# A change to a kernel

A Trainium2 kernel in raw Bass. Each change is traced through the code before it is run; then its result is given, and at the end why.

## The inputs

From the reference program:

~~~python
D_MODEL = 1024
BATCH = 1
SEQ = 512
DEPTH = 2
DEC_BATCH = 8
DEC_SEQ = 1
PAST_LEN = 2048
PAGE_SIZE = 128
PLE_DIM = 256
N_MIXERS = 2
N_A = (DEPTH + 1) // 2
N_B = DEPTH // 2
EPS = 1e-6
ML_HEADS = 4
ML_DV = D_MODEL // ML_HEADS
ML_DK = ML_DV // 2
ML_CHUNK = 64
ML_HK = ML_HEADS * ML_DK
ML_IN = 2 * ML_HK + 2 * D_MODEL + 2 * ML_HEADS
FORGET_BIAS = 3.0
SW_HEADS = 16
SW_KV_HEADS = 4
SW_HD = D_MODEL // SW_HEADS
SW_GROUP = SW_HEADS // SW_KV_HEADS
WINDOW = 128
SW_BLOCK = WINDOW
SW_IN = (SW_HEADS + 2 * SW_KV_HEADS) * SW_HD
ROPE_THETA = 10000.0
D_FF = 2816
CONV_W = 3
kernel_name = "hybrid_mlstm_swa_convffn_decode_step"
_drawn_inputs = setup_inputs
def setup_inputs(seed: int = 0) -> dict:
    key = jax.random.key(seed)
    ks = iter(jax.random.split(key, 32))
    def nrm(shape, scale=1.0):
        return jax.random.normal(next(ks), shape, jnp.float32) * scale
    nbuf = min(WINDOW, PAST_LEN)
    D = D_MODEL
    return {
        "x_prompt": nrm((BATCH, SEQ, D)),
        "x_sample": nrm((DEC_BATCH, DEC_SEQ, D)),
        "p_prompt": nrm((DEPTH, BATCH, SEQ, PLE_DIM)),
        "p_sample": nrm((DEPTH, DEC_BATCH, DEC_SEQ, PLE_DIM)),
        "state_mlstm_C": nrm((N_A, DEC_BATCH, ML_HEADS, ML_DK, ML_DV)),
        "state_mlstm_n": nrm((N_A, DEC_BATCH, ML_HEADS, ML_DK)),
        "state_mlstm_m": nrm((N_A, DEC_BATCH, ML_HEADS)),
        "cache_swa_k": nrm((N_B, DEC_BATCH, nbuf, SW_KV_HEADS, SW_HD)),
        "cache_swa_v": nrm((N_B, DEC_BATCH, nbuf, SW_KV_HEADS, SW_HD)),
        "state_conv": nrm((DEPTH, DEC_BATCH, CONV_W - 1, 2 * D_FF)),
        "g_pre_mix": 1.0 + nrm((DEPTH, D), 0.02),
        "g_post_mix": 1.0 + nrm((DEPTH, D), 0.02),
        "g_pre_ffn": 1.0 + nrm((DEPTH, D), 0.02),
        "g_post_ffn": 1.0 + nrm((DEPTH, D), 0.02),
        "g_ple": 1.0 + nrm((DEPTH, D), 0.02),
        "ml_w_in": nrm((N_A, D, ML_IN), D ** -0.5),
        "ml_b_gate": nrm((N_A, 2 * ML_HEADS), 0.1) + jnp.repeat(jnp.array([0.0, FORGET_BIAS], jnp.float32), ML_HEADS),
        "ml_w_out": nrm((N_A, D, D), D ** -0.5),
        "sw_w_in": nrm((N_B, D, SW_IN), D ** -0.5),
        "sw_sinks": nrm((N_B, SW_HEADS), 0.5),
        "sw_w_out": nrm((N_B, SW_HEADS * SW_HD, D), (SW_HEADS * SW_HD) ** -0.5),
        "ffn_w_up": nrm((DEPTH, D, 2 * D_FF), D ** -0.5),
        "ffn_conv_w": nrm((DEPTH, CONV_W, 2 * D_FF), CONV_W ** -0.5),
        "ffn_conv_b": nrm((DEPTH, 2 * D_FF), 0.02),
        "ffn_w_down": nrm((DEPTH, D_FF, D), D_FF ** -0.5),
        "ple_w_proj": nrm((DEPTH, PLE_DIM, D), PLE_DIM ** -0.5),
        "ple_w_gate": nrm((DEPTH, D, D), D ** -0.5),
    }
def setup_inputs(seed=0):
    import zlib
    import numpy as np
    out = dict(_drawn_inputs(seed))
    spreads = {}
    factors = {'g_post_ffn': 3.377, 'g_ple': 200.0, 'sw_sinks': 8.0}
    for name, (base, spread) in spreads.items():
        noise = np.random.default_rng([zlib.crc32(name.encode()), seed]).standard_normal(out[name].shape)
        drawn = base * np.exp(spread * noise) if base else spread * noise
        out[name] = __import__('jax').numpy.asarray(drawn.astype(out[name].dtype))
    for name, factor in factors.items():
        out[name] = (out[name] * factor).astype(out[name].dtype)
    return out
~~~

## The kernel

This version passes the check below. Parts that the changes do not touch are left out, as marked.

~~~python
from contextlib import ExitStack
import concourse.bass as bass
from concourse import mybir
F32 = mybir.dt.float32
F32R = mybir.dt.float32r
BF16 = mybir.dt.bfloat16
ALU = mybir.AluOpType
ACT = mybir.ActivationFunctionType
AXX = mybir.AxisListType.X
P = 128
D = 1024
KT = D // P
SEQ, DEC = 512, 8
T = SEQ + DEC
HT = T // 2
NL = 2
# ... lines 17 to 19 left out
NB = SEQ // P
# ... lines 21 to 25 left out
FT = 22
UP = 2 * FT
DKH = FT // 2
EKT = 2
KMAX = DKH
# ... lines 31 to 36 left out
SPLIT = 3
# ... lines 38 to 45 left out
NRING, NEXTRA = 3, 5
# ... lines 47 to 71 left out
        _last[_slot] = _c
        _c += 1
READ0, YREAD0, ACC0, SUM, MA0 = {}, {}, {}, {}, {}
_r = _y = _a = _n = _m = 0
# ... lines 76 to 84 stand in the diff
        _m += SPLIT
    if _s == "qkv":
        _a += 1 + KT
    for _h in (0, 1) if _s in ("mout", "sout", "down0", "down1") else (0,) if _s == "qkv" else ():
        _n += 1
        SUM[_s, _h] = _n
XSET = {"kv": 0, "mout": KT, "up0": 2 * KT, "ple0": 4 * KT, "qkv": 6 * KT, "sout": 7 * KT, "up1": 7 * KT + 4 * NB + 1,
        "ple1": 9 * KT + 4 * NB + 1}
SQ0 = {"kv": 0, "up0": KT, "ple0": 3 * KT, "up1": 5 * KT, "ple1": 7 * KT}
ADD0 = {"mout": 0, "down0": 2 * KT, "sout": 4 * KT, "down1": 6 * KT}
# ... lines 95 to 101 stand in the diff
C_SEL = 5 * P
C_THREE = C_SEL + NH * P
C_EYE = C_THREE + DEC
C_ALL = C_EYE + DEC * DEC
SSTEP = 40
STOK = 32 * (NH - 1) + DEC
class Chain:
    def __init__(self, eng, sem):
        self.eng, self.sem, self.n = eng, sem, 0
    def did(self, ins):
        ins.then_inc(self.sem, 1)
        self.n += 1
    def link(self, ins):
        self.did(ins)
        self.eng.wait_ge(self.sem, self.n)
def build(nc, g):
    with ExitStack() as ctx:
        def at(name, shape, offset, dt=F32):
            return nc.alloc_sbuf_tensor_at(name, shape, dt, offset=offset)
        def size(shape, width=4):
# ... lines 122 to 133 left out
        def sem(name):
            return ctx.enter_context(nc.semaphore(name))
# ... lines 136 to 143 left out
        blocks = [KMAX] * NRING + [KT] * NEXTRA
# ... lines 145 to 153 left out
        cg = sb("cg", [P, T])
        cv = sb("cv", [P, T])
        rotated = at("rotated", [P, 2, T], sb.top)
        sq = sb("sq", [P, 2, T])
        acc = sb("acc", [P, T])
        rstd = sb("rstd", [P, T])
# ... lines 160 to 171 left out
        ones = const[:, C_ONES:C_ONES + P]
# ... lines 173 to 179 left out
        sg = [u[:, r, 2:2 + T] for r in range(2)] + [gate_more[:, r, :] for r in range(2)]
# ... lines 181 to 199 left out
        squares_ple = at("squares_ple", [P, 3 * KT // 2, HT], arena)
# ... lines 201 to 285 left out
        sums = psum("sums", [P, 2, 512])
# ... lines 287 to 290 left out
        s_x_tile = [sem(f"x_tile_in{k}") for k in range(3)]
        s_x_mid, s_const_rest = sem("x_middle_in"), sem("const_rest_in")
        s_wg0, s_wg, s_gpart, s_gsum, s_gread = (sem("gate_weights_zero"),
# ... lines 294 to 300 stand in the diff
        s_mm, s_read = sem("chunk_done"), sem("tile_read")
        s_eps, s_h = sem("eps_set"), sem("embedding_added")
        s_xh, s_xr, s_sq, s_squ = sem("x_high"), sem("x_ready"), sem("squared"), sem("squares_summed")
        s_acc, s_ss, s_root, s_rootp = sem("acc_done"), sem("sum_ready"), sem("root_ready"), sem("pre_root_ready")
        s_yr, s_dve, s_act = sem("y_read"), sem("dve_step"), sem("act_step")
# ... lines 306 to 349 left out
        def tokens(q):
            return slice(q * HT, (q + 1) * HT)
# ... lines 352 to 371 left out
        def square(stage, q, k):
            if stage[:2] == "up":
                return squares_up[int(stage[2])][:, KT * q + k, :]
            if q == 0 and k < KT // 2:
                return sg[k // 2][:, tokens(k % 2)]
            return squares_ple[:, KT * q + k - KT // 2, :]
# ... lines 378 to 405 left out
        def turned(gi):
# ... lines 407 to 410 left out
        HALF = KT // 2 * P
# ... lines 412 to 516 left out
        def _(pool):
# ... lines 518 to 594 left out
            for layer in range(NL):
                up, down, ple = f"up{layer}", f"down{layer}", f"ple{layer}"
# ... lines 597 to 614 left out
                if layer == 0:
                    pool.wait_ge(s_mm, CHUNK0["ple0"] + 1 + NEXTRA)
                    nc.gpsimd.memset(qpad[:], 0.0).then_inc(s_qz, 1)
                    for dst, src in ((sinks[:], g.sinks), (cos_t[:], g.cos_t), (sin_t[:], g.sin_t)):
                        pool.dma_start(dst, src).then_inc(s_swc, 16)
# ... lines 620 to 627 left out
                    pool.wait_ge(s_ss, SUM["qkv", 0])
                    nc.gpsimd.memset(acc[:], 0.0).then_inc(s_acc, 1)
# ... lines 630 to 635 left out
        def _(act):
            chain = Chain(act, s_act)
            def high(stage, k):
# ... lines 639 to 641 left out
                nc.scalar.activation(wH[j][:, 0:n], raw[j][:, 0:n], ACT.Copy).then_inc(s_high, 1)
# ... lines 643 to 645 left out
            def root(stage, q, dst):
                act.wait_ge(s_ss, SUM[stage, q])
                nc.scalar.activation(dst[:, tokens(q)], sums[:, q, 0:HT], ACT.Sqrt, bias=eps[:, 0:1],
                                     scale=1.0 / D).then_inc(s_root, 1)
# ... lines 650 to 659 stand in the diff
                                     scale=gains[:, layer, norm, k:k + 1]).then_inc(s_xh, 1)
                nc.scalar.activation(square(stage, q, k), h[:, k, tokens(q)], ACT.Square).then_inc(s_sq, 1)
            def y_unit(stage, y, c, q, layer, norm):
                if stage[:4] == "down":
# ... lines 664 to 675 left out
                if k >= 2:
                    act.wait_ge(s_acc, acc0 + k - 1)
                nc.scalar.activation(sq[:, k % 2, tokens(q)], src, ACT.Square).then_inc(s_yr, 1)
            def first_high(c, half):
                act.wait_ge(s_raw[c] if half else s_raw0[c], 16)
                part = slice(half * HALF, (half + 1) * HALF)
                nc.scalar.activation(wH[c][:, part], raw[c][:, part], ACT.Copy).then_inc(s_high if half else s_high0, 1)
# ... lines 683 to 687 left out
            for k in range(KT):
# ... lines 689 to 700 left out
                nc.scalar.activation(xH[:, k, :], h[:, k, :], ACT.Copy,
                                     scale=gains[:, 0, G_PRE_MIX, k:k + 1]).then_inc(s_xh, 1)
            for k in range(SQA):
                nc.scalar.activation(squares[:, k, :], h[:, k, :], ACT.Square).then_inc(s_sq, 1)
            high("kv", 2)
            act.wait_ge(s_part, 1)
            nc.scalar.activation(gpart[:], sums[:, 0, 0:HT], ACT.Copy).then_inc(s_gpart, 1)
            high("kv", 3)
            act.wait_ge(s_squ, KT)
            nc.scalar.activation(halves(rstd[:]), sums[:, :, 0:HT], ACT.Sqrt, bias=eps[:, 0:1],
                                 scale=1.0 / D).then_inc(s_root, 1)
# ... lines 712 to 746 left out
            def numerators(n):
                for b in range(NB):
                    if b % 2 == 0:
                        act.wait_ge(s_den, 2 * n + b // 2 + 1)
                    nc.scalar.activation(ytok[n % 2][:, b, :], num_bank(b)[:, 0:DV], ACT.Copy,
                                         scale=rden[:, NB * (n % 2) + b:NB * (n % 2) + b + 1]).then_inc(s_nr, 1)
# ... lines 753 to 755 left out
            def x_high(n):
                act.wait_ge(s_afin, n + 2)
                for k in (2 * n, 2 * n + 1):
                    nc.scalar.activation(xH[:, k, :], o_tile(k), ACT.Copy).then_inc(s_xh, 1)
# ... lines 760 to 779 left out
            def feed_forward(layer, mixer, y, beside):
                up, down, pw, ple = f"up{layer}", f"down{layer}", f"pw{layer}", f"ple{layer}"
# ... lines 782 to 806 left out
                y_unit(mixer, y, 5, 1, layer, G_POST_MIX)
                inputs(up, 7, 0, layer, G_PRE_FFN)
                y_unit(mixer, y, 6, 1, layer, G_POST_MIX)
                y_unit(mixer, y, 7, 1, layer, G_POST_MIX)
                root(mixer, 1, cg)
                pre_root(up, 0)
                for k in range(KT):
# ... lines 814 to 820 stand in the diff
                def hid_high(p):
                    act.wait_ge(s_gated, FT * layer + p + 1)
                    nc.scalar.activation(touch[:], eps[:], ACT.Copy)
                    nc.scalar.activation(hidH[:, p, :], cv[:], ACT.Copy).then_inc(s_hh, 1)
                for c in range(UP):
                    if c > SPLIT:
                        high(*ahead(up, c + 2))
                    r, dst = c % 2, (cg, cv)[c % 2]
                    if r:
                        act.wait_ge(s_cc, UP * layer + c)
                        nc.scalar.activation(cg[:], cg[:], ACT.Silu).then_inc(s_silu, 1)
# ... lines 832 to 836 left out
                    nc.scalar.activation(dst[:], u[:, r, 2:], ACT.Identity, bias=taps[:, r, 3:4],
                                         scale=taps[:, r, 2:3]).then_inc(s_ca, 1)
                hid_high(FT - 1)
                for c in range(COUNT[down] - 2):
                    high(down, c + 2)
                    if c == 4:
                        act.wait_ge(s_p, 16 * (layer + 1))
                        nc.scalar.activation(pH[:], pin[:], ACT.Copy).then_inc(s_ph, 1)
                    if c % 2:
                        k = c // 2
                        act.wait_ge(s_mm, CHUNK0[down] + c + 1)
                        src = bank(down, k)[:, :, 0:HT]
                        nc.scalar.activation(halves(y_down[:, k, :]), src, ACT.Copy,
                                             scale=gains[:, layer, G_POST_FFN, k:k + 1])
                        if k >= 2:
                            act.wait_ge(s_acc, ACC0[down] + k)
                        nc.scalar.activation(halves(sq[:, k % 2, :]), src, ACT.Square).then_inc(s_yr, 1)
                high(pw, 0)
                load_sqrt()
                def p_copy(j):
                    for q in range(2):
# ... lines 858 to 861 left out
                        nc.scalar.activation(pwo[:, j, tokens(q)], p_bank(j)[:, q, 0:HT], ACT.Copy).then_inc(s_pwr, 1)
                def ple_input(k, q):
                    inputs(ple, k, q, layer, G_PLE)
                y_unit(down, y_down, KT - 1, 0, layer, G_POST_FFN)
                root(down, 0, cg)
                for k in range(3):
                    ple_input(k, 0)
                high(pw, 1)
# ... lines 870 to 877 stand in the diff
                ple_input(6, 0)
                p_copy(3)
                ple_input(7, 0)
                high(ple, 0)
                p_copy(4)
# ... lines 883 to 902 stand in the diff
                    act.wait_ge(s_read, READ0[ple] + c + 1)
                    nc.scalar.activation(sg[c % 4], sg[c % 4], ACT.Sigmoid).then_inc(s_sig, 1)
                def last_sigmoid():
                    for i, piece in enumerate(PIECES):
                        act.wait_ge(s_read, READ0[ple] + KT + i)
                        nc.scalar.activation(sg[3][:, piece], sg[3][:, piece], ACT.Sigmoid).then_inc(s_sig, 1)
                def next_high(c):
                    if layer + 1 < NL:
                        act.wait_ge(s_h, KT * layer + c + 1)
                        nc.scalar.activation(pxH[:, c, :], h[:, c, :], ACT.Copy,
                                             scale=gains[:, layer + 1, G_PRE_MIX, c:c + 1]).then_inc(s_xh, 1)
                        if c >= 2:
                            act.wait_ge(s_acc, ACC0["qkv"] + c)
                        nc.scalar.activation(sq[:, c % 2, :], h[:, c, :], ACT.Square).then_inc(s_psq, 1)
# ... lines 917 to 980 left out
            for c in range(COUNT["qkv"]):
# ... lines 982 to 991 left out
                if c == 0:
                    act.wait_ge(s_ss, SUM["qkv", 0])
                    nc.scalar.activation(halves(rstd[:]), sums[:, :, 0:HT], ACT.Sqrt, bias=eps[:, 0:1],
                                         scale=1.0 / D).then_inc(s_root, 1)
# ... lines 996 to 1009 left out
        def _(pe):
# ... lines 1011 to 1037 left out
            def free_after(stage, k0):
                r = READ0[stage]
                if stage == "kv":
                    if k0 == SPLIT:
                        pe.wait_ge(s_gread, 1)
                    else:
                        pe.wait_ge(s_read, r + (k0 - 3 if k0 < SPLIT + 3 else k0 - 1))
                elif stage[:2] == "up" or stage[:3] == "ple":
# ... lines 1046 to 1082 stand in the diff
                    j = 2 * (k % 2) + q
                    mm = nc.tensor.matmul(sums[32 * j:32 * j + 32, 0, 0:HT], wg[:, k, :], h[:, k, tokens(q)],
                                          start=(k < 2), stop=(k >= KT - 2), skip_group_check=True)
                return mm
            def first_product(c, k, w, xpart, start=False):
                for q in range(2):
                    nc.tensor.matmul(bank("kv", c)[:, q, 0:HT], w[SLOT[c]][:, k * P:k * P + P], xpart[:, k, tokens(q)],
# ... lines 1090 to 1155 left out
            def memory_query(b):
                pe.wait_ge(s_cnew, b + 1)
                for n in range(NH):
                    mm = nc.tensor.matmul(sums[32 * n:32 * n + DEC, 1, 0:DV], qmask[:, b % 2, n, :],
                                          cring[:, b % 2, n, :], start=b == 0, stop=b == DEC - 1,
                                          skip_group_check=True)
# ... lines 1162 to 1250 left out
            def mixer_units(stage, q, between):
                for k0 in range(KT):
# ... lines 1253 to 1259 left out
                    if n >= 4:
                        pe.wait_ge(s_yr, YREAD0[stage] + n - 3)
# ... lines 1262 to 1278 left out
            def first_half(stage, c, freed, between=lambda k: None):
                weights_ready(CHUNK0[stage] + c)
                pe.wait_ge(*freed)
                out = bank(stage, c)[:, 0, 0:HT]
                for k in range(KT):
                    if c == 0:
                        pe.wait_ge(s_xr, XSET[stage] + k + 1)
                    mm = half_product(CHUNK0[stage] + c, k, X, k, 0, out, k == 0, k == KT - 1)
                    between(k)
                mm.then_inc(s_ma, 1)
            def second_half(stage, c, k0, k1):
                out = bank(stage, c)[:, 1, 0:HT]
                for k in range(k0, k1):
                    if c == 0:
                        pe.wait_ge(s_xr, XSET[stage] + KT + k + 1)
                    mm = half_product(CHUNK0[stage] + c, k, X, k, 1, out, k == 0, k == KT - 1)
                if k1 == KT:
                    mm.then_inc(s_mm, 1)
# ... lines 1297 to 1303 left out
            def feed_forward(layer, mixer, beside):
                up, down, pw, ple = f"up{layer}", f"down{layer}", f"pw{layer}", f"ple{layer}"
                mixer_units(mixer, 0, beside)
                def between(c, k):
                    if (c, k) == (0, 4):
# ... lines 1309 to 1329 stand in the diff
                d0, hid = CHUNK0[down], (hidH, hidL)
                for k0 in range(KT - 1):
                    for part in range(2):
                        c = d0 + 2 * k0 + part
                        if k0 == 0:
                            pe.wait_ge(s_hid, FT * layer + (part + 1) * DKH)
                        weights_ready(c)
                        if part == 0:
                            if k0 < 2:
                                pe.wait_ge(s_read, READ0[up] + UP - 1 + k0)
                            else:
                                pe.wait_ge(s_yr, YREAD0[down] + k0 - 1)
# ... lines 1342 to 1345 left out
                pe.wait_ge(s_yr, YREAD0[down] + KT - 2)
                for q in range(2):
                    out = bank(down, KT - 1)[:, q, 0:HT]
                    for part in range(2):
# ... lines 1350 to 1352 left out
                        for k in range(DKH):
                            mm = half_product(c, k, hid, part * DKH + k, q, out, k == 0 and part == 0,
                                              k == DKH - 1 and part == 1)
                            if q == 1 and part == 0 and k == 4:
                                y_sum(down, 0)
# ... lines 1358 to 1361 left out
                pe.wait_ge(s_pr, layer + 1)
                for j in range(KT):
                    c, jj = CHUNK0[pw] + j // 4, j % 4
# ... lines 1365 to 1395 stand in the diff
                        chunk(ple, c, X)
                    else:
                        last_chunk(ple)
            feed_forward(0, "mout", lambda c: None)
            def turn_values():
                pe.wait_ge(s_read, READ0["qkv"] + 2)
                pe.wait_ge(s_side, KT)
                pe.wait_ge(s_root, ROOT["qkv", 0])
# ... lines 1404 to 1410 left out
            def window_scores(gi):
# ... lines 1412 to 1422 left out
                for e in range(2):
                    for half in range(2):
# ... lines 1425 to 1428 left out
                        nc.tensor.matmul(banks[half][:, e, at0 + 2 * HD - HD * m + k0:at0 + 3 * HD], queries[r, gp, m * P:m * P + P],
                                         qk[r, gp // 2, k0:HD * m + HD], start=e == 0, stop=False,
                                         skip_group_check=True)
# ... lines 1432 to 1504 left out
            def first_chunks():
                def tiles(c, k0, k1):
# ... lines 1507 to 1521 left out
                mm.then_inc(s_ss, 1)
# ... lines 1523 to 1572 left out
        def _(dve):
            chain = Chain(dve, s_dve)
            def low(stage, k):
                c = CHUNK0[stage] + k
                j, n = SLOT[c], depth(c) * P
# ... lines 1578 to 1594 stand in the diff
                nc.vector.scalar_tensor_tensor(out=xL[:, k, tokens(q)], in0=h[:, k, tokens(q)],
                                               scalar=gains[:, layer, norm, k:k + 1],
                                               in1=xH[:, k, tokens(q)].bitcast(F32), op0=ALU.mult, op1=ALU.subtract
                                               ).then_inc(s_xr, 1)
# ... lines 1599 to 1627 left out
            def add_unit(stage, c, q):
                dve.wait_ge(s_yr, YREAD0[stage] + KT * q + c + 1)
                dve.wait_ge(s_acc, ACC0[stage] + 1 + KT * q + c)
                nc.vector.tensor_tensor(acc[:, tokens(q)], acc[:, tokens(q)], sq[:, c % 2, tokens(q)], ALU.add
                                        ).then_inc(s_acc, 1)
            def clear_acc():
                nc.vector.memset(acc[:], 0.0).then_inc(s_acc, 1)
            def first_low(c, half):
                dve.wait_ge(s_high if half else s_high0, c + 1)
                part = slice(half * HALF, (half + 1) * HALF)
# ... lines 1638 to 1654 left out
            for k in range(SQA, KT):
                nc.vector.tensor_tensor(squares[:, k, :], h[:, k, :], h[:, k, :], ALU.mult).then_inc(s_sq, 1)
            dve.wait_ge(s_sq, KT)
            chain.did(nc.vector.tensor_tensor(squares[:, 0:4, :], squares[:, 0:4, :], squares[:, 4:8, :], ALU.add))
            low("kv", 2)
            dve.wait_ge(s_dve, chain.n)
# ... lines 1661 to 1667 stand in the diff
                    dve.wait_ge(s_gsum, 1)
                    nc.vector.scalar_tensor_tensor(out=halves(cg[0:GROWS, :]), in0=sums[0:GROWS, :, 0:HT], scalar=1.0,
                                                   in1=halves(rstd[0:GROWS, :]), op0=ALU.mult, op1=ALU.mult
# ... lines 1671 to 1673 left out
                    chain.did(nc.vector.tensor_scalar(ig, cg[0:NH, :], gbias[0:NH, 0:1], None, ALU.add))
                    chain.link(nc.vector.tensor_scalar(fg, cg[GATE2:GATE2 + NH, :],
# ... lines 1676 to 1698 left out
            def turn_blocks(group, n0, n1):
                for n in range(n0, n1):
                    a, b = divmod(n, 4)
                    rows, features = slice(32 * b, 32 * b + 32), slice(32 * a, 32 * a + 32)
                    if group == 0:
                        dst = ktok[rows, :, :, features].rearrange("p j n f -> p n j f")
                        src = kvq[features, 0:NH, 0:SEQ].rearrange("p n (j b t) -> p b n j t", b=4, t=32)[:, b]
                    else:
                        i, m = 4 * group, 2 * (group - 1)
                        dst = vtok[rows, :, m:m + 2, 0:2 * P].rearrange("p j n (h a f) -> p a n h j f", h=2, f=32)[:, a]
# ... lines 1709 to 1712 left out
            def rows_to_columns(out, rows):
                blocks = rows.rearrange("p (j b t) -> p j b t", b=4, t=32)
# ... lines 1715 to 1865 left out
            def sample_outputs():
# ... lines 1867 to 1872 left out
                dve.wait_ge(s_dve, chain.n)
# ... lines 1874 to 1896 left out
            def feed_forward(layer, mixer, y, beside):
                up, down, pw, ple = f"up{layer}", f"down{layer}", f"pw{layer}", f"ple{layer}"
                for c in range(KT):
# ... lines 1900 to 1902 left out
                    if c < KT - 1:
                        add_unit(mixer, c, 0)
                dve.wait_ge(s_cw, 32 * (layer + 1))
                for j in range(CW - 1):
                    chain.did(nc.vector.tensor_tensor(prev[:, :, j, :], prev[:, :, j, :],
                                                      convw[:, :, j:j + 1].to_broadcast([P, UP, DEC]), ALU.mult))
                dve.wait_ge(s_dve, chain.n)
# ... lines 1910 to 1916 stand in the diff
                step(2, 0)
                add_unit(mixer, 1, 1)
                step(3, 0)
                step(4, 0)
                add_unit(mixer, 2, 1)
                low(up, 0)
                step(5, 0)
                add_unit(mixer, 3, 1)
                step(6, 0)
                low(up, 1)
                step(7, 0)
                add_unit(mixer, 4, 1)
                step(8, 0)
                step(9, 0)
# ... lines 1931 to 1941 stand in the diff
                low(up, 3)
                pre_one_over(up, 1)
                def read_up(c):
# ... lines 1945 to 1948 left out
                def conv(c):
                    r, dst = c % 2, (cg, cv)[c % 2]
# ... lines 1951 to 1954 left out
                    nc.vector.scalar_tensor_tensor(out=dst[:, 0:SEQ], in0=ur[:, 1:SEQ + 1], scalar=taps[:, r, 1:2],
                                                   in1=dst[:, 0:SEQ], op0=ALU.mult, op1=ALU.add).then_inc(s_c1, 1)
# ... lines 1957 to 1959 left out
                    nc.vector.scalar_tensor_tensor(out=dst[:, 0:SEQ], in0=ur[:, 0:SEQ], scalar=taps[:, r, 0:1],
                                                   in1=dst[:, 0:SEQ], op0=ALU.mult, op1=ALU.add).then_inc(s_cc, 1)
                    if r:
                        dve.wait_ge(s_silu, FT * layer + c // 2 + 1)
                        dve.wait_ge(s_cc, UP * layer + c + 1)
                        nc.vector.tensor_tensor(cv[:], cg[:], cv[:], ALU.mult).then_inc(s_gated, 1)
# ... lines 1966 to 1979 left out
                for c in range(COUNT[down] - 2):
# ... lines 1981 to 1984 left out
                    if c % 2:
                        k = c // 2
                        dve.wait_ge(s_yr, YREAD0[down] + k + 1)
                        dve.wait_ge(s_acc, ACC0[down] + k + 1)
                        nc.vector.tensor_tensor(acc[:], acc[:], sq[:, k % 2, :], ALU.add).then_inc(s_acc, 1)
                low(pw, 0)
                dve.wait_ge(s_yr, YREAD0[down] + KT)
                dve.wait_ge(s_acc, ACC0[down] + KT)
# ... lines 1993 to 2010 stand in the diff
                low(ple, 3)
                pre_one_over(ple, 1)
                for c in range(2):
                    gate_read(c)
                low(ple, 4)
                gate_read(2)
                low(ple, 5)
# ... lines 2018 to 2020 left out
                def embed_square(c):
                    dve.wait_ge(s_psq, c + 1)
                    dve.wait_ge(s_acc, ACC0["qkv"] + c + 1)
                    nc.vector.tensor_tensor(acc[:], acc[:], sq[:, c % 2, :], ALU.add).then_inc(s_acc, 1)
                def gated_sum(c):
# ... lines 2026 to 2029 left out
                    nc.vector.tensor_tensor(cv[:], sg[c % 4], pwo[:, c, :], ALU.mult).then_inc(s_side, 1)
                    dve.wait_ge(s_side, KT * layer + c + 1)
                    nc.vector.tensor_tensor(h[:, c, :], h[:, c, :], cv[:], ALU.add).then_inc(s_h, 1)
# ... lines 2033 to 2040 left out
                def last_chunk():
                    n, c = KT * (layer + 1), KT - 1
                    def read(i):
                        piece, q = PIECES[i], int(i > 0)
                        from0 = slice(piece.start - HT * q, piece.stop - HT * q)
                        if i == 0:
                            dve.wait_ge(s_ma, MA0[ple] + SPLIT + 1)
# ... lines 2048 to 2051 left out
                    def gate(i):
                        piece = PIECES[i]
                        dve.wait_ge(s_sig, n + i)
                        nc.vector.tensor_tensor(cv[:, piece], sg[3][:, piece], pwo[:, c, piece], ALU.mult).then_inc(s_side, 1)
                    def add(i):
                        piece = PIECES[i]
                        dve.wait_ge(s_side, n + i)
                        nc.vector.tensor_tensor(h[:, c, piece], h[:, c, piece], cv[:, piece], ALU.add).then_inc(s_h, 1)
# ... lines 2060 to 2221 left out
                    dve.wait_ge(s_xh, XSET["sout"] + 4 * NB + 1)
                    nc.vector.tensor_tensor(xL[:, :, SEQ:T], att[:, :, SEQ:T], xH[:, :, SEQ:T].bitcast(F32), ALU.subtract
                                            ).then_inc(s_xr, 1)
# ... lines 2225 to 2231 stand in the diff
                if c == 2:
                    turned_values()
                g = c + 1 - FIRST
# ... lines 2235 to 2296 left out
    half = HD // 2
# ... lines 2298 to 2302 left out
def kernel(**inputs):
# ... lines 2304 to 2310 left out
    both = lambda x, y: _features(np, np.concatenate([x, y], axis=0))
    hk = NH * P
    gates = 2 * hk + 2 * D + np.arange(2 * NH)
    kv = seq(hk, NH) + seq(2 * hk, KT)
# ... lines 2315 to 2317 left out
    qkv = seq((NQ + NKV) * HD, 2) + seq(NQ * HD, 2) + list(qcols.reshape(KT, P))
# ... lines 2319 to 2326 left out
    for layer in range(NL):
# ... lines 2328 to 2382 left out
    rows = o["newrows"].reshape(NL, P, FT, 2, 2 + DEC).transpose(0, 4, 3, 2, 1).reshape(NL, 2 + DEC, UP * P)
# ... lines 2384 to 2395 left out
~~~

## The check

Each version is built for the chip and then run in the instruction-level simulator with its race detector on. The run must end, and the outputs must be finite and agree with the reference within bounds. A version can fail by a data race, a semaphore race, a deadlock, NaN or inf, wrong values, a read of memory that it has not written, or a refusal by the build. The simulator fills memory that was never written with NaN and refuses most reads of bytes that still belong to an earlier tile.

## Change 1, to the kernel above

~~~diff
--- before.py
+++ after.py
@@ -76,9 +76,9 @@
 for _s in ORDER:
     READ0[_s], YREAD0[_s], ACC0[_s], MA0[_s] = _r, _y, _a, _m
     if _s in ("mout", "sout"):
-        _y, _a, _m = _y + 2 * KT, _a + 2 * KT, _m + KT
+        _y, _a, _m = _y + 2 * KT, _a + 2 * KT + 1, _m + KT
     elif _s[:4] == "down":
-        _y, _a, _m = _y + KT + 1, _a + KT + 1, _m + 1
+        _y, _a, _m = _y + KT + 1, _a + KT + 2, _m + 1
     elif _s[:2] != "pw":
         _r += COUNT[_s]
     if _s[:2] == "up" or _s[:3] == "ple":
@@ -95,7 +95,7 @@
 ROOT = {("kv", 0): 1, ("mout", 0): 2, ("mout", 1): 3, ("down0", 0): 4, ("down0", 1): 5, ("qkv", 0): 6,
         ("sout", 0): 7, ("sout", 1): 8, ("down1", 0): 9, ("down1", 1): 10}
 PREROOT = {(s, q): 2 * i + q + 1 for i, s in enumerate(("up0", "ple0", "up1", "ple1")) for q in range(2)}
-GROUPED = {sq: n + 1 for n, sq in enumerate(sq for sq in PREROOT if sq[0][:2] != "up" or sq[1])}
+FOLDED = {sq: n + 1 for n, sq in enumerate(PREROOT)}
 POST = {"up0": "mout", "ple0": "down0", "up1": "sout", "ple1": "down1"}
 G_PRE_MIX, G_POST_MIX, G_PRE_FFN, G_POST_FFN, G_PLE = range(5)
 C_IDENT, C_ONES, C_CAUSAL, C_BAND = 0, P, 2 * P, 3 * P
@@ -294,7 +294,6 @@
                                                           sem("gate_weights_ready"), sem("gate_parts_read"),
                                                           sem("gate_rows"), sem("gate_rows_read"))
         s_part, s_sqadd = sem("gate_parts_done"), sem("squares_added")
-        s_psum, s_psumr = sem("pre_squares_by_group"), sem("pre_squares_by_group_read")
         s_fold = sem("pre_squares_added")
         s_raw0 = [sem(f"first_weights_in{c}") for c in range(2)]
         s_high0, s_low0 = sem("first_weights_high"), sem("first_weights_low")
@@ -650,10 +649,7 @@
             def pre_root(stage, q):
                 act.wait_ge(s_squ, KT + PREROOT[stage, q])
                 nc.scalar.activation(rstd[:, tokens(q)], sums[:, q, 0:HT], ACT.Sqrt, bias=eps[:, 0:1],
-                                     scale=1.0 / (32 * D if (stage, q) in GROUPED else D)).then_inc(s_rootp, 1)
-            def group_sums(stage, q):
-                act.wait_ge(s_psum, GROUPED[stage, q])
-                nc.scalar.activation(square(stage, q, 0), sums[:, q, 0:HT], ACT.Copy).then_inc(s_psumr, 1)
+                                     scale=1.0 / D).then_inc(s_rootp, 1)
             def inputs(stage, k, q, layer, norm):
                 act.wait_ge(s_added, ADD0[POST[stage]] + KT * q + k + 1)
                 nc.scalar.activation(xH[:, k, tokens(q)], h[:, k, tokens(q)], ACT.Copy,
@@ -814,7 +810,6 @@
                     inputs(up, k, 1, layer, G_PRE_FFN)
                     if k == 2:
                         high(up, 3)
-                group_sums(up, 1)
                 pre_root(up, 1)
                 high(up, 4)
                 high(up, 5)
@@ -870,8 +865,8 @@
                 y_unit(down, y_down, KT - 1, 1, layer, G_POST_FFN)
                 ple_input(3, 0)
                 p_copy(0)
+                ple_input(4, 0)
                 root(down, 1, cg)
-                ple_input(4, 0)
                 p_copy(1)
                 p_copy(2)
                 ple_input(5, 0)
@@ -883,20 +878,17 @@
                 p_copy(5)
                 high(ple, 1)
                 ple_input(0, 1)
-                group_sums(ple, 0)
                 p_copy(6)
                 high(ple, 2)
                 ple_input(1, 1)
                 p_copy(7)
-                ple_input(2, 1)
+                for k in range(2, KT - 1):
+                    ple_input(k, 1)
                 pre_root(ple, 0)
-                ple_input(3, 1)
-                for k in range(4, KT):
-                    ple_input(k, 1)
+                ple_input(KT - 1, 1)
                 high(ple, 3)
-                group_sums(ple, 1)
+                pre_root(ple, 1)
                 high(ple, 4)
-                pre_root(ple, 1)
                 for c in range(5, KT):
                     high(ple, c)
                 def sigmoid(c):
@@ -1046,37 +1038,18 @@
                     pe.wait_ge(s_read, r + (k0 - 2 if k0 < SPLIT + 2 else k0 - 1))
                 elif r + k0 >= 2:
                     pe.wait_ge(s_read, r + k0 - 1)
-            def square_group(stage, q, part):
-                pe.wait_ge(s_sq, SQ0[stage] + KT * q + 4 * part + 4)
-                if part == 0:
-                    pe.wait_ge(s_root, ROOT[POST[stage], q])
-                for j in range(4):
-                    mm = nc.tensor.matmul(sums[32 * j:32 * j + 32, q, 0:HT], ones[:, 0:32], square(stage, q, 4 * part + j),
-                                          start=(part == 0), stop=(part == 1), skip_group_check=True)
-                if part:
-                    mm.then_inc(s_psum, 1)
             def square_sum(stage, q):
-                if (stage, q) in GROUPED:
-                    pe.wait_ge(s_psumr, GROUPED[stage, q])
-                else:
-                    pe.wait_ge(s_root, ROOT[POST[stage], q])
-                    pe.wait_ge(s_fold, int(stage[2]) + 1)
+                pe.wait_ge(s_root, ROOT[POST[stage], q])
+                pe.wait_ge(s_fold, FOLDED[stage, q])
                 nc.tensor.matmul(sums[:, q, 0:HT], ones, square(stage, q, 0), start=True, stop=True).then_inc(s_squ, 1)
             def y_sum(stage, q):
-                whole = q == 0
-                n = KT if q == 0 or stage[:4] == "down" else 2 * KT - 1
+                n = KT + q if stage[:4] == "down" else KT + KT * q
                 pe.wait_ge(s_acc, ACC0[stage] + 1 + n)
                 if q == 0:
                     pe.wait_ge(s_root, ROOT[stage, 0] - 1)
                     if stage[:4] == "down":
                         pe.wait_ge(s_rootp, PREROOT["up" + stage[4], 1])
-                mm = nc.tensor.matmul(sums[:, q, 0:HT], ones, acc[:, tokens(q)], start=True, stop=whole)
-                if whole:
-                    mm.then_inc(s_ss, 1)
-                    return
-                pe.wait_ge(s_yr, YREAD0[stage] + (KT * (q + 1) if stage[:4] != "down" else KT + q))
-                nc.tensor.matmul(sums[:, q, 0:HT], ones, sq[:, (KT - 1) % 2, tokens(q)], start=False, stop=True
-                                 ).then_inc(s_ss, 1)
+                nc.tensor.matmul(sums[:, q, 0:HT], ones, acc[:, tokens(q)], start=True, stop=True).then_inc(s_ss, 1)
             X = (xH, xL)
             def gate_parts(k):
                 for q in range(2):
@@ -1309,21 +1282,19 @@
                         y_sum(mixer, 0)
                 mixer_units(mixer, 1, between)
                 y0 = YREAD0[mixer]
-                first_half(up, 0, (s_yr, y0 + (15 if layer else 13)),
-                           lambda k: y_sum(mixer, 1) if k == 1 else square_sum(up, 0) if k == 3 else None)
+                def norm_sums(k):
+                    if k == 3:
+                        y_sum(mixer, 1)
+                        square_sum(up, 0)
+                first_half(up, 0, (s_yr, y0 + (15 if layer else 13)), norm_sums)
                 first_half(up, 1, (s_yr, y0 + 15))
                 first_half(up, 2, (s_yr, y0 + 16))
-                for k in range(4):
+                for k in range(6):
                     for c in range(SPLIT):
                         second_half(up, c, k, k + 1)
-                square_group(up, 1, 0)
-                square_group(up, 1, 1)
-                for c in range(2):
-                    second_half(up, c, 4, 5)
                 square_sum(up, 1)
-                second_half(up, 2, 4, 5)
                 for c in range(SPLIT):
-                    second_half(up, c, 5, KT)
+                    second_half(up, c, 6, KT)
                 for c in range(SPLIT, UP):
                     free_after(up, c)
                     chunk(up, c, X)
@@ -1365,31 +1336,29 @@
                     if jj == 0:
                         weights_ready(c)
                     for q in range(2):
+                        if j == 1 and q == 1:
+                            pe.wait_ge(s_yr, YREAD0[down] + KT + 1)
                         if j >= 2:
                             pe.wait_ge(s_pwr, 2 * KT * layer + 2 * (j - 2) + q + 1)
                         for k in range(EKT):
                             mm = half_product(c, EKT * jj + k, (pH, pL), k, q, p_bank(j)[:, q, 0:HT], k == 0, k == EKT - 1)
                         mm.then_inc(s_mm if jj == 3 and q == 1 else s_pw, 1)
-                    if j == 0:
+                    if j == 1:
                         y_sum(down, 1)
-                    if j == 5:
-                        square_group(ple, 0, 0)
-                        square_group(ple, 0, 1)
                 yd = YREAD0[down]
-                square_sum(ple, 0)
                 first_half(ple, 0, (s_yr, yd + KT - 1))
                 first_half(ple, 1, (s_pwr, 2 * KT * (layer + 1)))
                 first_half(ple, 2, (s_pwr, 2 * KT * (layer + 1)))
                 for k in range(3):
                     for c in range(SPLIT):
                         second_half(ple, c, k, k + 1)
-                square_group(ple, 1, 0)
-                square_group(ple, 1, 1)
-                for c in range(SPLIT):
-                    second_half(ple, c, 3, 4)
+                square_sum(ple, 0)
+                for k in range(3, 6):
+                    for c in range(SPLIT):
+                        second_half(ple, c, k, k + 1)
                 square_sum(ple, 1)
                 for c in range(SPLIT):
-                    second_half(ple, c, 4, KT)
+                    second_half(ple, c, 6, KT)
                 for c in range(SPLIT, KT):
                     free_after(ple, c)
                     if layer + 1 < NL or c < KT - 1:
@@ -1578,17 +1547,50 @@
                 dve.wait_ge(s_high, c + 1)
                 nc.vector.tensor_tensor(wL[j][:, 0:n], raw[j][:, 0:n], wH[j][:, 0:n].bitcast(F32),
                                         ALU.subtract).then_inc(s_low, 1)
-            def one_over(stage, q, dst):
+            def invert(rows, scratch):
+                blocks = rows.shape[-1] // 32
+                whole = 32 * blocks
+                blocked, turned = (t[:, 0:whole].rearrange("p (b t) -> p b t", t=32) for t in (rows, scratch))
+                column = turned[:, :, 0:1]
+                chain.did(nc.vector.transpose(turned, blocked))
+                chain.did(nc.vector.reciprocal(rows[:, whole:], rows[:, whole:]))
+                dve.wait_ge(s_dve, chain.n)
+                chain.link(nc.vector.reciprocal(column, column))
+                chain.link(nc.vector.transpose(blocked, column.to_broadcast([P, blocks, 32])))
+            def one_over(stage, q, dst, scratch):
                 dve.wait_ge(s_root, ROOT[stage, q])
-                chain.link(nc.vector.reciprocal(dst, dst))
+                invert(dst, scratch)
             def pre_one_over(stage, q):
                 dve.wait_ge(s_rootp, PREROOT[stage, q])
-                chain.link(nc.vector.reciprocal(rstd[:, tokens(q)], rstd[:, tokens(q)]))
-            def fold_squares(stage, q):
+                invert(rstd[:, tokens(q)], cg[:, tokens(q)])
+            def fold_squares(stage, q, between=lambda: None):
                 dve.wait_ge(s_sq, SQ0[stage] + KT * q + KT)
                 tiles = squares_up[int(stage[2])][:, KT * q:KT * q + KT, :]
                 for n in (4, 2):
                     chain.link(nc.vector.tensor_tensor(tiles[:, 0:n, :], tiles[:, 0:n, :], tiles[:, n:2 * n, :], ALU.add))
+                between()
+                nc.vector.tensor_tensor(tiles[:, 0, :], tiles[:, 0, :], tiles[:, 1, :], ALU.add).then_inc(s_fold, 1)
+            def fold_embedding_squares(stage, part):
+                half = KT // 4
+                tiles = square(stage, 0, 0), square(stage, 0, 1)
+                if part < 2:
+                    early, late = sg[part], squares_ple[:, half * part:half * part + half, :].rearrange("p k t -> p (k t)")
+                    dve.wait_ge(s_sq, SQ0[stage] + KT)
+                    chain.did(nc.vector.tensor_tensor(early, early, late, ALU.add))
+                    return
+                dve.wait_ge(s_dve, chain.n)
+                if part == 2:
+                    chain.did(nc.vector.tensor_tensor(sg[0], sg[0], sg[1], ALU.add))
+                else:
+                    nc.vector.tensor_tensor(tiles[0], tiles[0], tiles[1], ALU.add).then_inc(s_fold, 1)
+            def fold_late_squares(stage, part):
+                tiles = squares_ple[:, KT // 2:KT // 2 + KT, :]
+                dve.wait_ge(s_sq, SQ0[stage] + KT + (KT // 2 if part == 0 else KT))
+                if part == 0:
+                    chain.did(nc.vector.tensor_tensor(tiles[:, 0:2, :], tiles[:, 0:2, :], tiles[:, 2:4, :], ALU.add))
+                    return
+                chain.link(nc.vector.tensor_tensor(tiles[:, 4:6, :], tiles[:, 4:6, :], tiles[:, 6:8, :], ALU.add))
+                chain.link(nc.vector.tensor_tensor(tiles[:, 0:2, :], tiles[:, 0:2, :], tiles[:, 4:6, :], ALU.add))
                 nc.vector.tensor_tensor(tiles[:, 0, :], tiles[:, 0, :], tiles[:, 1, :], ALU.add).then_inc(s_fold, 1)
             def x_low(stage, k, q, layer, norm):
                 dve.wait_ge(s_xh, XSET[stage] + KT * q + k + 1)
@@ -1661,7 +1663,7 @@
             chain.link(nc.vector.tensor_tensor(squares[:, 0:2, :], squares[:, 0:2, :], squares[:, 2:4, :], ALU.add))
             nc.vector.tensor_tensor(squares[:, 0, :], squares[:, 0, :], squares[:, 1, :], ALU.add).then_inc(s_sqadd, 1)
             low("kv", 3)
-            one_over("kv", 0, rstd[:])
+            one_over("kv", 0, rstd[:], cg[:])
             fg, ig, ea = u[0:NH, 0, 0:T], cv[0:NH, :], u[0:NH, 1, 0:T]
             def kv_gates():
                     dve.wait_ge(s_rows0, 2)
@@ -1910,7 +1912,7 @@
                 chain.link(nc.vector.tensor_tensor(prev[:, :, 0, :], prev[:, :, 0, :], prev[:, :, 1, :], ALU.add))
                 add_unit(mixer, KT - 1, 0)
                 step = residual(mixer, up, y, layer, G_PRE_FFN)
-                one_over(mixer, 0, cg[:, tokens(0)])
+                one_over(mixer, 0, cg[:, tokens(0)], rstd[:, tokens(0)])
                 step(0, 0)
                 step(1, 0)
                 add_unit(mixer, 0, 1)
@@ -1931,11 +1933,12 @@
                 low(up, 2)
                 add_unit(mixer, 5, 1)
                 add_unit(mixer, 6, 1)
-                fold_squares(up, 0)
+                fold_squares(up, 0, lambda: add_unit(mixer, KT - 1, 1))
                 dve.wait_ge(s_pad, layer + 1)
-                one_over(mixer, 1, cg[:, tokens(1)])
+                one_over(mixer, 1, cg[:, tokens(1)], rstd[:, tokens(1)])
                 for k in range(KT + 2):
                     step(k, 1)
+                fold_squares(up, 1)
                 pre_one_over(up, 0)
                 for c in range(2):
                     first_read(up, c, u[:, c, 2:])
@@ -1993,18 +1996,29 @@
                 nc.vector.tensor_tensor(acc[:, tokens(0)], acc[:, tokens(0)], sq[:, (KT - 1) % 2, tokens(0)], ALU.add
                                         ).then_inc(s_acc, 1)
                 step = residual(down, ple, y_down, layer, G_PLE)
-                one_over(down, 0, cg[:, tokens(0)])
+                one_over(down, 0, cg[:, tokens(0)], rstd[:, tokens(0)])
                 for k in range(KT + 2):
                     step(k, 0)
+                    if k == 5:
+                        dve.wait_ge(s_yr, YREAD0[down] + KT + 1)
+                        dve.wait_ge(s_acc, ACC0[down] + KT + 1)
+                        nc.vector.tensor_tensor(acc[:, tokens(1)], acc[:, tokens(1)], sq[:, (KT - 1) % 2, tokens(1)], ALU.add
+                                                ).then_inc(s_acc, 1)
                     if k == 6:
                         low(pw, 1)
-                one_over(down, 1, cg[:, tokens(1)])
+                    if k == 7:
+                        one_over(down, 1, cg[:, tokens(1)], rstd[:, tokens(1)])
                 for k in range(KT + 2):
                     step(k, 1)
-                    if k in (1, 3, 4):
-                        low(ple, {1: 0, 3: 1, 4: 2}[k])
+                    if k in (0, 2, 3):
+                        low(ple, {0: 0, 2: 1, 3: 2}[k])
+                    if 4 <= k < KT:
+                        fold_embedding_squares(ple, k - 4)
+                    if k == KT:
+                        fold_late_squares(ple, 0)
                 def gate_read(c):
                     (scaled_read if c > 1 else second_read)(ple, c, sg[c % 4])
+                fold_late_squares(ple, 1)
                 pre_one_over(ple, 0)
                 for c in range(2):
                     first_read(ple, c, sg[c])
@@ -2225,7 +2239,7 @@
             for c in range(COUNT["qkv"]):
                 if c == 0:
                     low("qkv", 2)
-                    one_over("qkv", 0, rstd[:])
+                    one_over("qkv", 0, rstd[:], cg[:])
                 scaled_read("qkv", c, vs[:, c, :] if c < 2 else u[:, c % 2, 0:T], scale=QK_SCALE if c >= 4 else 1.0)
                 if 0 < c < COUNT["qkv"] - 1:
                     low(*ahead("qkv", c + 2))
~~~

### Trace

1. Hunks in order.
- `ACC0` bases: +1 for mixers, +1 for down.
- `GROUPED` becomes `FOLDED` (8 entries).
- `s_psum` and `s_psumr` are dropped.
- ACT: `group_sums` is dropped, the sqrt scale is always 1/D, and `root(down,1)`, `ple_input` and `pre_root(ple,*)` move.
- PE: `square_group` is dropped, `square_sum` waits on `s_fold`, `y_sum` becomes one matmul, `y_sum(down,1)` moves after j=1, and an `s_yr` wait is added at j=1, q=1.
- DVE: new `invert` (transpose, narrow reciprocal, transpose back) with scratch `cg` or `rstd`; `fold_embedding_squares` and `fold_late_squares` on `sg`/`squares_ple`; additional acc adds; shifted `low(ple)`.

2. Acc counts. Mixer: one clear, `add_unit` q=0 c=0..7, then q=1 c=0..6 plus the new (7,1). That is 1+8+8=17=2*KT+1. `y_sum` waits for ACC0+1+8=9 and ACC0+1+16=17. Down: clear 1, k=0..6 gives 7, last q=0 gives 1, last q=1 gives 1, total 10=KT+2. `n = KT + q` waits 9 and 10. Both bases match.

3. Does dropping `s_yr` in `y_sum` expose acc or sq? PE no longer reads sq. The new adds wait `YREAD0+KT*q+c+1`=16 (mixer) or `YREAD0+KT+1`=9 (down, 7+2 reads) before reading sq. The `s_acc` wait carries that order to PE.

4. `FOLDED` order: up0 q0=1, q1=2, ple0 q0=3, q1=4, up1 5, 6, ple1 7, 8. DVE increments come in that order: `fold_squares(up,0)`, `(up,1)`, embedding part 3, late part 1. `s_squ` still gets one increment per `square_sum`, in PREROOT order.

5. Fold arithmetic. Up q=1 uses tiles 8..15, folding 4, 2, then 1 into tile 8, which is `square(stage,1,0)`. Ple q=0: tiles 0,1 are the halves of `sg[0]`, 2,3 those of `sg[1]`, and 4..7 are `squares_ple[0:4]`. Part 0 adds tiles 4,5 to 0,1 (2*260=520 columns, equal to T). Part 1 adds 6,7 to 2,3. Part 2 waits chain.n and adds `sg[1]`; part 3 waits again and adds tile 1 to tile 0. Ple q=1 is `squares_ple[4:12]`: 0:2+=2:4 after four squares, 4:6+=6:8, a link covering both, 0:2+=4:6, a link, then the last add. All eight tiles are counted once. With full `ones` there is no 32-fold repetition, so scale 1/D is right.

6. `invert` on HT=260: blocks=8, whole=256, tail 4; on T=520: 16, 512, tail 8. All partitions of `rows` hold the same sum, as the ones matmul leaves it. After the 32x32 block transpose, `turned[p,b,0]` is rows[32b+p%32]. Its reciprocal, repeated over 32 columns and transposed, yields out[p,b,t]=1/rows[32b+t]. Columns 1..31 of scratch are written but unused. The tail reciprocal touches disjoint bytes, and `dve.wait_ge(s_dve, chain.n)` covers both before the column operation. Each later RAW has a link, as the Trainium skill's VectorE page requires: its drain does not make a same-engine read-after-write safe. Operands are fp32 in SBUF starting at partition 0. On a zero-step transpose input the Trainium skill does not say; no printed line shows a refusal, so it remains a residual risk.

7. Scratch lifetime. Could `pre_root(up,0)` on ACT overwrite `rstd` while `one_over(mixer,0)` uses it? It waits `s_squ`, PE waits `s_fold`, and DVE folds after that linked inversion. `one_over(mixer,1)` uses tokens(1), and `pre_root(up,1)` needs fold 2, issued later. In ple, folds 3 and 4 both follow the two down inversions. `cg` as scratch in `pre_one_over(up,1)`: the conv ACTIVATE into `cg` needs the completed `u`, whose second-half read comes after both inversions as far as printed. For "kv", `cg` is filled later by `kv_gates`, on DVE. Other aliases of `cg` at qkv are in omitted lines.

8. Up-stage cycle? PE at k=3 of `first_half(up,0)` waits for acc 17. DVE reaches it inside `fold_squares(up,0)`, after a wait for the eight q=0 squares. ACT issues `inputs(up,7,0)` before `y_unit(7,1)`, and neither needs the new sum. Then `root(mixer,1)`, `one_over(mixer,1)` and the q=1 steps follow. ACT blocks in `pre_root(up,0)` only on fold 1, issued before DVE waits for that root. No cycle. Later, `square_sum(up,1)` needs fold 2, which needs only the ACT inputs.

9. PSUM in pw. Formerly the `s_yr` 9 wait stood before all of j=1; now j=1, q=0 starts without it. Is the q=0 half of the last down bank already read? `y_sum(down,0)`, issued earlier on PE, waited for acc 9, and the DVE add behind it waited `YREAD0[down]+KT`. The q=1 half has the new wait. The halves are 2 KiB apart by the `[P,2,512]` layout style; `p_bank` itself is left out.

10. Down/ple cycle? DVE adds at k=5 of the q=0 loop. ACT issues `y_unit(7,1)` before `ple_input(3,0)`. PE finishes j=1 without `s_pwr`, then sums. ACT `root(down,1)` sits after `ple_input(4,0)`, whose addition DVE has made by about step 5. DVE's `one_over` at k=7 follows. `ple_input(5,0)` needs p_copy(2), hence PE j=2, past the already satisfiable sum. Closed.

11. Next, `pre_root(ple,0)` sits after `ple_input(6,1)`. Fold 3 is at k=7 of the q=1 loop, where a lagging x_low needs at most tile 5 or 6, already issued. PE gets to `square_sum(ple,0)` with second halves k=0..2 only, and all p_copies precede. The k=8 late fold wants four q=1 squares, available. The k=9 x_low(7) wants `ple_input(7,1)`, released by fold 3. Fold 4 then releases `pre_root(ple,1)`, ahead of `high(ple,4)`, which DVE wants only later. The shifted `low(ple,0..2)` at k=0,2,3 wait on highs issued before the inputs those DVE steps need next.

12. `sums` banks: `square_sum` waits ROOT of the same q before overwriting. `first_read(ple,0,sg[0])` overwrites the folded tile only after `pre_one_over(ple,0)` waited `s_rootp`, hence after the matmul read it.

13. Weighing: counts, folds and cross-engine orders close. The riskiest new access is the borrowed `rstd`/`cg` scratch, closed by `s_fold` before `s_squ` before `pre_root`. Residual doubt lies in the broadcast transpose operand and omitted aliases. The forecast is a pass.

Verdict before the run: it passes the check (chance of passing: 82 in 100).

### Result

The version passed the check. It also gave the right result on a Trainium2 chip.

## Why change 1 passed

A near version failed with a data race:

~~~text
PsumBankConflict: PSUM bank conflict (core 0): Activation READ(tile0) and the earlier PE WRITE(tile0) both use PSUM bank 1, partitions 0-31, and nothing orders them: the earlier instruction is PE instruction #4881 and engine Activation is only synchronized with PE instructions through #4862.
Prior Instruction I-7731 :  PE Matmult out=[dt.float32@tile0_set+512:[[1024, 128], [1, 260]]] in=[dt.float32r@pH_78_set+260:[[1040, 128], [1, 260]], dt.float32r@wH0_52_set+256:[[1408, 128], [1, 128]]] start_tensor_calc=True stop_tensor_calc=False tile_size=(128, 128) tile_position=(0, 0) 
[cut]
~~~

From that version to this one:

~~~diff
--- before.py
+++ after.py
@@ -1337,4 +1337,6 @@
                         weights_ready(c)
                     for q in range(2):
+                        if j == 1 and q == 1:
+                            pe.wait_ge(s_yr, YREAD0[down] + KT + 1)
                         if j >= 2:
                             pe.wait_ge(s_pwr, 2 * KT * layer + 2 * (j - 2) + q + 1)
@@ -1348,9 +1350,9 @@
                 first_half(ple, 1, (s_pwr, 2 * KT * (layer + 1)))
                 first_half(ple, 2, (s_pwr, 2 * KT * (layer + 1)))
-                second_half(ple, 0, 0, 1)
+                for k in range(3):
+                    for c in range(SPLIT):
+                        second_half(ple, c, k, k + 1)
                 square_sum(ple, 0)
-                for c in range(1, SPLIT):
-                    second_half(ple, c, 0, 1)
-                for k in range(1, 6):
+                for k in range(3, 6):
                     for c in range(SPLIT):
                         second_half(ple, c, k, k + 1)
@@ -2005,5 +2007,6 @@
                     if k == 6:
                         low(pw, 1)
-                one_over(down, 1, cg[:, tokens(1)], rstd[:, tokens(1)])
+                    if k == 7:
+                        one_over(down, 1, cg[:, tokens(1)], rstd[:, tokens(1)])
                 for k in range(KT + 2):
                     step(k, 1)
@@ -2016,6 +2019,6 @@
                 def gate_read(c):
                     (scaled_read if c > 1 else second_read)(ple, c, sg[c % 4])
+                fold_late_squares(ple, 1)
                 pre_one_over(ple, 0)
-                fold_late_squares(ple, 1)
                 for c in range(2):
                     first_read(ple, c, sg[c])
~~~

The place most easily broken is the second product of the `pw` stage. Before the change, `y_sum(down, 1)` ran after `j == 0` and waited for `s_yr` at `YREAD0[down] + 9`. That also held PE back until ACT had read the last down tile's q=1 half. The change moves this sum after `j == 1` and drops its `s_yr` wait, so j=1, q=1 would start with nothing ordering it.

`if j == 1 and q == 1: pe.wait_ge(s_yr, YREAD0[down] + KT + 1)` restores the order. The near version lacks it. Its message names a PE Matmult reading `pH` at +260 (q=1) and `wH0` at +256, which is column block 2, so jj=1, k=0. It writes `tile0` at +512, PSUM bank 1. The conflicting Activation READ is likely the q=1 read in `y_unit(down, y_down, KT - 1, 1, ...)`, the ninth `s_yr` increment of the stage.

The q=0 half needs no such line: `y_sum(down, 0)` waits for the ninth `s_acc` step, whose add waited for the eighth read.

The deciding rule is in the message and in the Trainium skill's PSUM page: two engines on one bank and quadrant must be ordered.

The trace in hindsight. The forecast was right. Step 9 decided it: it saw that the old `s_yr` 9 wait had stood before all of j=1, closed q=0 through acc 9 and the eighth read, and q=1 through the new wait. The recount agrees: 17 and 10 `s_acc` steps, waits 9/17 and 9/10, eight folds, 256+4 and 512+8 columns.

Step 13 calls the borrowed `rstd`/`cg` scratch the riskiest access; the near run broke at the step 9 bank instead. Step 9 leaned on the left-out `p_bank`; the message's +512 in a 1024-element row supports the spacing. Steps 7, 10 and 11 lean partly on left-out lines (`cg` aliases, the offsets inside `residual`). The result settles the zero-step transpose input and these doubts for the simulator; the chip gave the right result too.

To carry over. When a matmul that carried a read-completion wait is moved later or loses that wait, list every PSUM write it used to stand in front of, and check bank half by bank half that another wait still orders each write after the other engine's read.
